# A change to a kernel

A Trainium2 kernel in Tile for eight cores. Each change is traced through the code before it is run; then its result is given, and at the end why.

## The inputs

From the reference program:

~~~python
D_MODEL = 1024
BATCH = 1
SEQ = 1024
DEPTH = 1
N_META = 16
D_INNER = 2 * D_MODEL
D_ATTN = D_INNER // 4
D_CONV = D_INNER // 4
D_SSM = D_INNER // 2
ATTN_HEADS = 4
ATTN_QK_DIM = D_ATTN // (2 * ATTN_HEADS)
ATTN_V_DIM = 2 * ATTN_QK_DIM
SCONV_WIDTH = 3
SSM_HEAD_DIM = 64
SSM_HEADS = D_SSM // SSM_HEAD_DIM
SSM_GROUPS = 4
SSM_STATE = 128
SSM_CONV_WIDTH = 4
SSM_CONV_DIM = D_SSM + 2 * SSM_GROUPS * SSM_STATE
CHUNK = 128
N_PAD = CHUNK - N_META
NORM_EPS = 1e-5
MASK_VALUE = -1e30
IN_SPLIT_SIZES = (D_ATTN, D_ATTN, D_ATTN, D_ATTN,
                  D_CONV, D_CONV, D_CONV, D_CONV,
                  D_SSM, SSM_CONV_DIM, SSM_HEADS)
N_IN = sum(IN_SPLIT_SIZES)
IN_SPLIT_POINTS = tuple(int(s) for s in np.cumsum(IN_SPLIT_SIZES)[:-1])
kernel_name = "hybrid_diffattn_shortconv_ssd_meta"
_drawn_inputs = setup_float32
def setup_float32(seed: int = 0) -> dict:
    key = jax.random.key(0)
    ks = jax.random.split(key, 16)
    nrm = jax.random.normal
    dt0 = jnp.exp(jax.random.uniform(ks[11], (DEPTH, SSM_HEADS), minval=math.log(1e-3), maxval=math.log(1e-1)))
    return {
        "x": nrm(ks[0], (BATCH, SEQ, D_MODEL), jnp.float32),
        "meta_tokens": nrm(ks[1], (N_META, D_MODEL), jnp.float32),
        "norm_w": 1.0 + 0.02 * nrm(ks[2], (DEPTH, D_MODEL), jnp.float32),
        "w_in": nrm(ks[3], (DEPTH, D_MODEL, N_IN), jnp.float32) * D_MODEL ** -0.5,
        "w_out": nrm(ks[4], (DEPTH, D_INNER, D_MODEL), jnp.float32) * D_INNER ** -0.5,
        "attn_lambda": 0.1 * nrm(ks[5], (DEPTH, 4, ATTN_QK_DIM), jnp.float32),
        "attn_norm_w": 1.0 + 0.02 * nrm(ks[6], (DEPTH, ATTN_V_DIM), jnp.float32),
        "sconv_w": nrm(ks[7], (DEPTH, SCONV_WIDTH, D_CONV), jnp.float32) * SCONV_WIDTH ** -0.5,
        "ssm_conv_w": nrm(ks[8], (DEPTH, SSM_CONV_WIDTH, SSM_CONV_DIM), jnp.float32) * SSM_CONV_WIDTH ** -0.5,
        "ssm_conv_b": 0.02 * nrm(ks[9], (DEPTH, SSM_CONV_DIM), jnp.float32),
        "ssm_a_log": jnp.log(jax.random.uniform(ks[10], (DEPTH, SSM_HEADS), minval=1.0, maxval=16.0)),
        "ssm_dt_bias": dt0 + jnp.log(-jnp.expm1(-dt0)),
        "ssm_d": 1.0 + 0.02 * nrm(ks[12], (DEPTH, SSM_HEADS), jnp.float32),
        "ssm_norm_w": 1.0 + 0.02 * nrm(ks[13], (DEPTH, D_SSM), jnp.float32),
        "final_norm_w": 1.0 + 0.02 * nrm(ks[14], (D_MODEL,), jnp.float32),
    }
def setup_float32(seed=0):
    import zlib
    import numpy as np
    out = dict(_drawn_inputs(seed))
    spreads = {}
    factors = {'norm_w': 2.699,
     'attn_lambda': 23.9,
     'attn_norm_w': 64.0,
     'ssm_conv_b': 29.152,
     'ssm_d': 64.0,
     'ssm_norm_w': 39.976,
     'final_norm_w': 8.251}
    for name, (base, spread) in spreads.items():
        noise = np.random.default_rng([zlib.crc32(name.encode()), seed]).standard_normal(out[name].shape)
        drawn = base * np.exp(spread * noise) if base else spread * noise
        out[name] = __import__('jax').numpy.asarray(drawn.astype(out[name].dtype))
    for name, factor in factors.items():
        out[name] = (out[name] * factor).astype(out[name].dtype)
    return out
def setup_inputs():
    return {k: jnp.asarray(v).astype(jnp.bfloat16) for k, v in setup_float32(0).items()}
~~~

## The kernel

This version passes the check below.

~~~python
import numpy as np
import ml_dtypes
from concourse import mybir
import concourse.bass as bass
from concourse.libnrt import get_dma_mask_from_physical, logical_to_physical_core_id
from concourse.replica_groups import PhysicalAddress
ALU = mybir.AluOpType
AF = mybir.ActivationFunctionType
AX = mybir.AxisListType
bf = mybir.dt.bfloat16
f32 = mybir.dt.float32
ds = bass.ds
G8 = [list(range(8))]
POOL = mybir.EngineType.Pool
EPS = 1e-5
def input_shard_spec():
    grp = ("core_b", "hbm")
    return {
        "sconv_w": (None, None, grp),
        "ssm_a_log": (None, grp),
        "ssm_dt_bias": (None, grp),
        "ssm_d": (None, grp),
        "ssm_norm_w": (None, grp),
    }
def _consts():
    i = np.arange(128)
    ident = np.eye(128)
    tri = (i[:, None] <= i[None, :]).astype(np.float64)
    ones = np.ones((128, 128))
    seg = np.where(i[:, None] <= i[None, :], 0.0, -1e30)
    packs = []
    for h in range(2):
        causal = np.where(i[None, :] <= i[:, None], 0.0, -1e30)
        am = np.zeros((128, 512))
        if h == 0:
            am[:, 256:384] = causal
            am[:, 384:512] = -1e30
        else:
            am[:, 384:512] = causal
        sel = np.zeros((128, 16))
        for j in range(16):
            sel[(16 * h) + j, j] = 1.0
        hc = np.zeros((128, 2))
        hc[:, 0] = h
        hc[:16, 1] = 1.0 - h
        packs.append(np.concatenate([sel, hc, am], axis=1))
    fold = (i[:, None] % 64 == i[None, :] % 64).astype(np.float64)
    fixed = np.concatenate([ident, tri, ones, seg, fold], axis=1)
    return fixed.astype(ml_dtypes.bfloat16), np.stack(packs).astype(ml_dtypes.bfloat16)
def _peer(arm, r):
    lg = arm.logical - arm.logical % 8 + r
    ph = logical_to_physical_core_id(lg, arm.node_id_4, trn_type="TRN2")
    return PhysicalAddress.from_phys(ph, node_id=arm.node_id_4)
def _mask(arm, t):
    return get_dma_mask_from_physical(arm.pa.phys, t.phys)
def kernel(tc, ins, outs):
    nc = tc.nc
    out = outs[0]
    pid = nc.partition_id()
    hh = pid // 4
    p = pid % 4
    w_in = ins["w_in"][0]
    x = ins["x"][0]
    V, S, P, T = nc.vector, nc.scalar, nc.gpsimd, nc.tensor
    cfix, cvar = _consts()
    cfd = nc.inline_tensor(cfix)
    cvd = nc.inline_tensor(cvar)
    def after(later, earlier):
        tc.add_manual_dep(
            later.ins,
            earlier.ins.name,
            mybir.DependencyInfo(mybir.DependencyClass.NoSync, mybir.DependencyReason.DATA),
            reason="issue order",
        )
    last_in = {}
    def cmm(key, *a, **k):
        i = T.matmul(*a, skip_group_check=True, **k)
        if key in last_in:
            after(i, last_in[key])
        last_in[key] = i
        return i
    with tc.sbuf_pool(name="sb", bufs=1) as sb, tc.sbuf_pool(name="wk", bufs=2) as wk, \
            tc.psum_pool(name="mm", bufs=3) as pm, tc.psum_pool(name="at", bufs=4) as pat, tc.psum_pool(name="yy", bufs=1) as py, \
            tc.tile_pool(name="dr", bufs=1, space=bass.MemoryType.DRAM) as dram:
        def st(shape, dt, name):
            return sb.tile(shape, dt, name=name)
        def mmt(dt=f32):
            return pm.tile([128, 512 if dt == f32 else 1024], dt, name="mm")
        def att():
            return pat.tile([128, 512], f32, name="at")
        def accs():
            return py.tile([128, 512], f32, name="acc")
        cst = st([128, 640], bf, "cst")
        csv = st([128, 18 + 512], bf, "csv")
        D = st([128, 2, 8, 512], bf, "D")
        two = lambda a, i: D[:, a, i:i + 2, :].rearrange("q a c -> q (a c)")
        hx = [two(0, 2 * t) for t in range(4)]
        hal = two(1, 0)[0:32, :]
        pnw = st([8, 128], bf, "pnw")
        prow = st([10, 512], bf, "prow")
        bc8 = st([128, 8], bf, "bc8")
        lamb = st([128, 256], bf, "lamb")
        nc.scalar.dma_start(out=cst[:], in_=cfd[:, :])
        nc.scalar.dma_start(out=pnw[:], in_=ins["norm_w"][0].rearrange("(k c) -> k c", c=128))
        S.preload_act_table_set("natural_log_exp_and_others")
        P.dma_start(out=hal[0:16, :], in_=ins["meta_tokens"][:, :])
        P.dma_start(out=hal[16:32, :], in_=x[496:512, :])
        P.dma_start(out=bc8[:, 0:4], in_=ins["ssm_dt_bias"][0].partition_broadcast(128))
        P.dma_start(out=bc8[:, 4:8], in_=ins["ssm_a_log"][0].partition_broadcast(128))
        for t in range(4):
            nc.sync.dma_start(out=hx[t], in_=x[ds(hh * 512 + 128 * t, 128), :])
        nc.sync.dma_start(out=csv[:], in_=cvd[ds(hh, 1), :, :].rearrange("o p c -> (o p) c"))
        def wload(name, off, n, parts=None):
            t = st([128, 8, n], bf, name)
            c0 = 0
            for o, m in parts or [(off, n)]:
                nc.sync.dma_start(out=t[:, :, c0:c0 + m], in_=w_in[:, ds(o, m)].rearrange("(k q) c -> q k c", q=128))
                c0 += m
            return t
        wv = wload("wv", 0, 132, [(p * 128 + 1024, 128), (p * 4 + 7168, 4)])
        wk_ = wload("wk_", p * 128 + 512, 128)
        wq = wload("wq", p * 128, 128)
        wg = wload("wg", p * 128 + 1536, 128)
        wb = wload("wb", p * 128 + 6144, 128)
        wx = wload("wx", p * 256 + 5120, 256)
        cw = ins["ssm_conv_w"][0]
        cb_ = ins["ssm_conv_b"]
        V.memset(prow[:], 0.0)
        nc.sync.dma_start(out=prow[0:4, 0:256], in_=cw[:, ds(p * 256, 256)])
        nc.sync.dma_start(out=prow[0:4, 256:512].rearrange("j (s c) -> j s c", s=2),
                          in_=cw[:, 1024:2048].rearrange("j (s c) -> j s c", s=2)[:, :, ds(p * 128, 128)])
        cbrow = st([1, 3, 128], bf, "cbrow")
        for dst in (prow[4:5, 0:256], cbrow[:, 0:2, :].rearrange("o b c -> o (b c)")):
            nc.sync.dma_start(out=dst, in_=cb_[:, ds(p * 256, 256)])
        nc.sync.dma_start(out=prow[4:5, 256:512].rearrange("j (s c) -> j s c", s=2),
                          in_=cb_[:, 1024:2048].rearrange("j (s c) -> j s c", s=2)[:, :, ds(p * 128, 128)])
        P.dma_start(out=cbrow[:, 2, :], in_=cb_[:, ds(p * 128 + 1536, 128)])
        P.dma_start(out=prow[5:8, 0:128], in_=ins["sconv_w"][0])
        P.dma_start(out=prow[8:9, 0:128], in_=ins["attn_norm_w"][0:1, :])
        P.dma_start(out=prow[8:9, 128:384], in_=ins["ssm_norm_w"][:, :])
        P.dma_start(out=prow[9:10, 0:256].rearrange("o (a r) -> o a r", a=4), in_=ins["ssm_d"][0:1, :].unsqueeze(2).to_broadcast([1, 4, 64]))
        nc.sync.dma_start(out=lamb[:], in_=ins["attn_lambda"][0].rearrange("a b -> (a b)").partition_broadcast(128))
        wc = wload("wc", p * 128 + 6656, 128)
        wcc = wload("wcc", p * 128 + 2560, 128)
        wch = wload("wch", p * 128 + 3072, 128)
        wgc = wload("wgc", p * 128 + 3584, 128)
        wcb = wload("wcb", p * 128 + 2048, 128)
        wz = wload("wz", p * 256 + 4096, 256)
        wo = [st([128, 4, 1024], bf, f"wo{i}") for i in range(4)]
        def load_wo(i, gate):
            V.tensor_copy(wo[i][0:1, 0, 0:1], gate)
            nc.sync.dma_start(out=wo[i][:], in_=ins["w_out"][0][512 * i:512 * i + 512, :].rearrange("(k q) c -> q k c", q=128))
        xres = st([128, 2, 512], bf, "xres")
        fnw = st([128, 512], bf, "fnw")
        for n in range(2):
            for k in range(2):
                nc.sync.dma_start(out=xres[64 * n:64 * n + 64, k, :], in_=x[ds(pid * 64 + hh * 256 + 256 * k, 64), 512 * n:512 * n + 512])
            nc.sync.dma_start(out=fnw[64 * n:64 * n + 64, :], in_=ins["final_norm_w"][512 * n:512 * n + 512].partition_broadcast(64))
        ident = cst[:, 0:128]
        tri = cst[:, 128:256]
        ones = cst[:, 256:384]
        segm = cst[:, 384:512]
        sel = csv[:, 0:16]
        amask = csv[:, 18:530]
        eps = st([128, 1], f32, "eps")
        V.memset(eps[:], EPS)
        one = st([128, 1], f32, "one")
        V.memset(one[:], 1.0)
        KV0 = st([128, 1168], bf, "KV0")
        KV1 = st([128, 1024], bf, "KV1")
        def kcols(c):
            return KV0[:, c:] if c < 528 else KV1[:, c - 528:]
        def vchunk(j):
            if j == 0:
                return KV0[:, 1040:1168]
            t = KV0 if j < 5 else KV1
            o = 528 + 128 * (j - 1) if j < 5 else 512 + 128 * (j - 5)
            return t[:, o:o + 128]
        QG = st([128, 2, 2, 2, 128], bf, "QG")
        Sin = st([128, 256], f32, "Sin")
        YAd = st([128, 2, 4, 64], bf, "YAd")
        YCd = st([128, 4, 2, 64], bf, "YCd")
        YSd = st([128, 2, 4, 2, 64], bf, "YSd")
        KVl = st([128, 1168], bf, "KVl")
        V.memset(KVl[:, 1040:1168], 0.0)
        vl = lambda t: KVl[:, 1040:1168] if t == 0 else KVl[:, 400 + 128 * t:528 + 128 * t]
        QGl = st([128, 2, 2, 2, 128], bf, "QGl")
        raw = [st([128, 531], bf, f"raw{b}") for b in range(4)]
        for b in range(4):
            P.memset(raw[b][:, 0:3], 0.0)
        onesrow = st([1, 512], bf, "onesrow")
        P.memset(onesrow[:], 1.0)
        wrm = st([128, 512], bf, "wrm")
        V.memset(wrm[:], 0.0)
        def warm(n):
            ps = mmt()
            for i in range(n):
                T.matmul(ps[:], lhsT=wrm[:, 0:128], rhs=wrm[:], start=True, stop=True)
        HALF = [(0, 272), (272, 256)]
        def proj528(w, co=0):
            res = []
            for c0, n in HALF:
                ps = mmt()
                for k in range(8):
                    T.matmul(ps[:, 0:n], lhsT=w[:, k, co:co + 128], rhs=uT[:, k, c0:c0 + n], start=(k == 0), stop=(k == 7))
                res.append((ps, c0, n))
            return res
        def proj512(w, co=0):
            ps = mmt()
            for k in range(8):
                T.matmul(ps[:], lhsT=w[:, k, co:co + 128], rhs=uT[:, k, 16:528], start=(k == 0), stop=(k == 7))
            return ps
        uT = st([128, 8, 528], bf, "uT")
        ss = st([128, 5], f32, "ss")
        lr = st([128, 5], f32, "lr")
        rr = st([128, 5], f32, "rr")
        nw = st([128, 8], f32, "nw")
        dtr = st([128, 5, 4], f32, "dtr")
        P.memset(dtr[:], 0.0)
        cols = [(0, 16)] + [(16 + 128 * t, 128) for t in range(4)]
        srcs = [hal] + hx
        rows_ = lambda t: 32 if t == 0 else 128
        def sumsq(t, e):
            src, R = srcs[t], rows_(t)
            junk = two(1, (2, 4, 6, 2, 4)[t])
            if e is V:
                V.tensor_tensor_reduce(out=junk[:R], in0=src, in1=src, scale=1.0, scalar=0.0,
                                       op0=ALU.mult, op1=ALU.add, accum_out=ss[:R, t:t + 1])
            else:
                S.activation(out=junk[:R], in_=src, func=AF.Square, accum_out=ss[:R, t:t + 1])
        def rinv(t):
            R = rows_(t)
            S.activation(out=lr[:R, t:t + 1], in_=ss[:R, t:t + 1], func=AF.Ln, scale=1.0 / 1024, bias=eps[:R])
            S.activation(out=rr[:R, t:t + 1], in_=lr[:R, t:t + 1], func=AF.Exp, scale=-0.5)
        def norm_t(t):
            src, R = srcs[t], rows_(t)
            dg = wk.tile([128, 128], bf, name="dg")
            c0, n = cols[t]
            V.tensor_scalar(out=dg[:R, 0:n], in0=sel[0:32, :] if t == 0 else ident, scalar1=rr[:R, t:t + 1], scalar2=None, op0=ALU.mult)
            for g in range(2):
                pu = mmt()
                for j in range(4):
                    k = 4 * g + j
                    T.matmul(pu[:, n * j:n * j + n], lhsT=src[:, 128 * k:128 * k + 128], rhs=dg[:R, 0:n], start=True, stop=True)
                V.tensor_tensor(out=uT[:, 4 * g:4 * g + 4, c0:c0 + n],
                                in0=pu[:, 0:4 * n].rearrange("q (k c) -> q k c", k=4),
                                in1=nw[:, 4 * g:4 * g + 4].unsqueeze(2).to_broadcast([128, 4, n]), op=ALU.mult)
        vps = {}
        def vproj(t):
            c0, n = cols[t]
            ps = vps[t] = att()
            for k in range(8):
                T.matmul(ps[0:n, 0:132], lhsT=uT[:, k, c0:c0 + n], rhs=wv[:, k, :], start=(k == 0), stop=(k == 7))
        def vevac(t):
            n = cols[t][1]
            ps = vps[t]
            S.copy(out=vl(t)[0:n, :], in_=ps[0:n, 0:128])
            V.tensor_tensor(out=dtr[0:n, t, :], in0=ps[0:n, 128:132], in1=bc8[0:n, 0:4], op=ALU.add)
        with tc.manual_schedule(engines={mybir.EngineType.PE, mybir.EngineType.Activation, mybir.EngineType.DVE}):
            warm(7)
            sumsq(1, S)
            sumsq(2, V)
            pt = mmt(bf)
            T.transpose(pt[:, 0:8], pnw[:], ident[0:8, 0:8])
            V.tensor_copy(nw[:], pt[:, 0:8])
            rinv(1)
            norm_t(1)
            warm(2)
            rinv(2)
            sumsq(3, S)
            rinv(3)
            norm_t(2)
            warm(2)
            sumsq(4, S)
            rinv(4)
            norm_t(3)
            vproj(1)
            sumsq(0, S)
            rinv(0)
            norm_t(4)
            vproj(2)
            norm_t(0)
            vevac(1)
            vproj(3)
            vevac(2)
            vproj(4)
            vevac(3)
            vevac(4)
            def khalf(c0, n):
                ps = mmt()
                for k in range(8):
                    T.matmul(ps[:, 0:n], lhsT=wk_[:, k, :], rhs=uT[:, k, c0:c0 + n], start=(k == 0), stop=(k == 7))
                V.tensor_copy(out=KVl[:, c0:c0 + n], in_=ps[:, 0:n])
            khalf(272, 256)
            vproj(0)
            vevac(0)
            khalf(0, 272)
        ps = proj512(wq)
        S.activation(out=QGl[:, :, 0, :, :], in_=ps[:].rearrange("q (s e c) -> q e s c", s=2, e=2), func=AF.Copy, scale=0.125)
        pt2 = mmt(bf)
        for b in range(4):
            T.transpose(pt2[:, 10 * b:10 * b + 10], prow[:, 128 * b:128 * b + 128], ident[0:10, 0:10])
        par = st([128, 4, 10], f32, "par")
        V.tensor_copy(par[:].rearrange("q b r -> q (b r)"), pt2[:, 0:40])
        cwp = lambda b, j: par[:, b, j:j + 1]
        cbp = lambda b: par[:, b, 4:5]
        sw5 = st([128, 3], f32, "sw5")
        V.tensor_scalar(out=sw5[:], in0=par[:, 0, 5:8], scalar1=0.5, scalar2=None, op0=ALU.mult)
        anw = st([128, 1], f32, "anw")
        V.tensor_scalar(out=anw[:], in0=par[:, 0, 8:9], scalar1=0.4, scalar2=None, op0=ALU.mult)
        snw = st([128, 2], f32, "snw")
        V.tensor_scalar(out=snw[:], in0=par[:, 1:3, 8], scalar1=0.125, scalar2=None, op0=ALU.mult)
        d2 = st([128, 2], f32, "d2")
        V.tensor_scalar(out=d2[:], in0=par[:, 0:2, 9], scalar1=2.0, scalar2=None, op0=ALU.mult)
        dgw = st([128, 3, 4, 128], bf, "dgw")
        for b in range(3):
            for j in range(4):
                P.tensor_scalar(out=dgw[:, b, j, :], in0=ident, scalar1=cwp((0, 1, 3)[b], j), scalar2=None, op0=ALU.mult)
        hcol = st([128, 2], f32, "hcol")
        P.tensor_copy(hcol[:], csv[:, 16:18])
        dt = st([128, 5, 4], f32, "dt")
        ax = st([128, 20], f32, "ax")
        dtr2 = dtr[:].rearrange("q t d -> q (t d)")
        V.scalar_tensor_tensor(out=ax[:], in0=dtr2, scalar=-1.0, in1=dtr2, op0=ALU.mult, op1=ALU.max)
        S.activation(out=ax[:], in_=ax[:], func=AF.Exp, scale=-1.0)
        ln_dt = S.activation(out=ax[:], in_=ax[:], func=AF.Ln, bias=one[:])
        V.scalar_tensor_tensor(out=dt[:].rearrange("q t d -> q (t d)"), in0=dtr2, scalar=0.0, in1=ax[:], op0=ALU.max, op1=ALU.add)
        V.tensor_scalar(out=dt[:, 0, :], in0=dt[:, 0, :], scalar1=hcol[:, 1:2], scalar2=None, op0=ALU.mult)
        ea = st([128, 4], f32, "ea")
        after(S.activation(out=ea[:], in_=bc8[:, 4:8], func=AF.Exp), ln_dt)
        adt = st([128, 5, 4], f32, "adt")
        V.scalar_tensor_tensor(out=adt[:], in0=dt[:], scalar=-1.0, in1=ea[:].unsqueeze(1).to_broadcast([128, 5, 4]), op0=ALU.mult, op1=ALU.mult)
        ahl = st([128, 2, 20], bf, "ahl")
        adt2 = adt[:].rearrange("q t d -> q (t d)")
        V.tensor_copy(ahl[:, 0, :], adt2)
        V.tensor_tensor(out=ahl[:, 1, :], in0=adt2, in1=ahl[:, 0, :], op=ALU.subtract)
        dth = st([128, 5, 4], f32, "dth")
        V.tensor_scalar(out=dth[:], in0=dt[:], scalar1=0.5, scalar2=None, op0=ALU.mult)
        pa = mmt()
        for i, (m, c) in enumerate(((tri, 0), (ones, 20))):
            for s in range(2):
                cmm("acum", pa[:, c:c + 20], lhsT=m, rhs=ahl[:, s, :], start=(i == 0 and s == 0), stop=(i == 1 and s == 1))
        at = st([128, 2, 5, 4], f32, "at")
        V.tensor_copy(at[:].rearrange("q a t d -> q (a t d)"), pa[:, 0:40])
        pT = mmt()
        for s in range(2):
            cmm("acT", pT[0:16, 0:128], lhsT=ahl[:, s, 4:20], rhs=tri, start=(s == 0), stop=(s == 1))
        acT = st([16, 128], f32, "acT")
        V.tensor_copy(acT[:], pT[0:16, 0:128])
        acD = dram.tile([16, 128], f32, name="acD")
        rw = D[:, 0].rearrange("q a c -> q (a c)").bitcast(f32).rearrange("q (t c) -> q t c", t=4)
        nc.sync.dma_start(out=acD[:], in_=acT[:])
        nc.sync.dma_start(out=rw.rearrange("q t c -> q (t c)"), in_=acD[:].rearrange("r c -> (r c)").partition_broadcast(128))
        nacum = st([128, 5, 4], f32, "nacum")
        V.tensor_scalar(out=nacum[:], in0=at[:, 0], scalar1=-1.0, scalar2=None, op0=ALU.mult)
        dec = st([128, 5, 4], f32, "dec")
        S.activation(out=dec[:], in_=at[:, 1], func=AF.Exp)
        ws = st([128, 2, 5, 4], f32, "ws")
        suf = st([128, 5, 4], f32, "suf")
        V.tensor_copy(suf[:, 4, :], at[:, 1, 4, :])
        for t in (3, 2, 1, 0):
            V.tensor_tensor(out=suf[:, t, :], in0=suf[:, t + 1, :], in1=at[:, 1, t, :], op=ALU.add)
        V.tensor_tensor(out=ws[:, 0], in0=at[:, 1], in1=nacum[:], op=ALU.add)
        V.tensor_tensor(out=ws[:, 1], in0=suf[:], in1=nacum[:], op=ALU.add)
        S.activation(out=ws[:], in_=ws[:], func=AF.Exp)
        V.tensor_tensor(out=ws[:], in0=ws[:], in1=dth[:].unsqueeze(1).to_broadcast([128, 2, 5, 4]), op=ALU.mult)
        ps = proj512(wg)
        th = wk.tile([128, 512], f32, name="th")
        a = S.activation(out=th[:], in_=ps[:], func=AF.Tanh, scale=0.5)
        after(a, ln_dt)
        tanhs = [a]
        t1 = st([128, 512], bf, "t1")
        g_op = V.scalar_tensor_tensor(out=t1[:], in0=th[:], scalar=1.0, in1=ps[:], op0=ALU.add, op1=ALU.mult)
        V.tensor_copy(out=QGl[:, :, 1, :, :], in_=t1[:].rearrange("q (s e c) -> q e s c", s=2, e=2))
        with tc.collective(replica_groups=G8, shared_outs=[KV0[:], KV1[:], QG[:], Sin[:], YAd[:], YCd[:], YSd[:], D[:]], sems=11,
                           alternate_barrier_sems=True) as cc:
            sA, sB, sC = cc.sems[:3]
            sT, sS, sD = cc.sems[3:5], cc.sems[5:7], cc.sems[7:11]
            def send(arm, dst, src, r, sem):
                t = _peer(arm, r)
                cc.remote_dma(dst, src, remote_sem=sem, pid=t.pnc, routing_id=t.rid, dma_engine_mask=_mask(arm, t))
            for arm in tc.SwitchCoreId([POOL], n=128):
                me = arm.logical % 8
                h, mate = me >> 2, me ^ 4
                for r in (mate, me):
                    if h == 0:
                        send(arm, KV0[:], KVl[:], r, sA)
                    else:
                        send(arm, KV1[:], KVl[:, 16:1040], r, sA)
                    send(arm, QG[:, h], QGl[:, r >> 2], r, sA)
            cc.wait_inc(sA, 48, acquire=[KV0[:], KV1[:], QG[:]], expected_ns=2500)
            for i in (2, 3):
                load_wo(i, QG[0:1, 1, 1, 1, 0:1])
            XS = st([128, 2, 528], bf, "XS")
            BT = st([128, 528], bf, "BT")
            CT = st([128, 512], bf, "CT")
            def proj_raw(b, w, co=0):
                for ps, c0, n in proj528(w, co):
                    S.copy(out=raw[b][:, 3 + c0:3 + c0 + n], in_=ps[:, 0:n])
            def conv_pe(b, dst, spans, i):
                for c0, n, o0 in spans:
                    ps = mmt()
                    for j in range(4):
                        T.matmul(ps[:, 0:n], lhsT=dgw[:, i, j, :], rhs=raw[b][:, c0 + j:c0 + j + n], start=(j == 0), stop=False)
                    T.matmul(ps[:, 0:n], lhsT=cbrow[:, i, :], rhs=onesrow[:, 0:n], start=False, stop=True)
                    th = wk.tile([128, 512], f32, name="th")
                    tanhs.append(S.activation(out=th[:, 0:n], in_=ps[:, 0:n], func=AF.Tanh, scale=0.5))
                    V.scalar_tensor_tensor(out=dst[:, o0:o0 + n], in0=th[:, 0:n], scalar=1.0, in1=ps[:, 0:n], op0=ALU.add, op1=ALU.mult)
            def conv_dve(b, dst, c0, n):
                acc = st([128, 528], bf, "acc")
                V.tensor_scalar(out=acc[:, 0:n], in0=raw[b][:, c0:c0 + n], scalar1=cwp(b, 0), scalar2=cbp(b), op0=ALU.mult, op1=ALU.add)
                for j in range(1, 4):
                    V.scalar_tensor_tensor(out=acc[:, 0:n], in0=raw[b][:, c0 + j:c0 + j + n], scalar=cwp(b, j), in1=acc[:, 0:n], op0=ALU.mult, op1=ALU.add)
                th = st([128, 528], f32, "thb")
                tanhs.append(S.activation(out=th[:, 0:n], in_=acc[:, 0:n], func=AF.Tanh, scale=0.5))
                V.scalar_tensor_tensor(out=dst[:, 0:n], in0=th[:, 0:n], scalar=1.0, in1=acc[:, 0:n], op0=ALU.add, op1=ALU.mult)
            xb = st([128, 5, 384], bf, "xb")
            xdt = st([128, 5, 256], bf, "xdt")
            xdc = st([128, 5, 256], bf, "xdc")
            xen = st([128, 5, 256], bf, "xen")
            def token_major(t):
                c0, n = cols[t]
                pt = mmt(bf)
                for b in range(2):
                    T.transpose(pt[0:n, 128 * b:128 * b + 128], XS[:, b, c0:c0 + n], ident)
                T.transpose(pt[0:n, 256:384], BT[:, c0:c0 + n], ident)
                S.copy(out=xb[0:n, t, :], in_=pt[0:n, 0:384])
                xv = xb[0:n, t, 0:256].rearrange("q (d c) -> q d c", d=4)
                def mul(dst, wgt, e=V):
                    e.tensor_tensor(out=dst[0:n, t, :].rearrange("q (d c) -> q d c", d=4), in0=xv,
                                    in1=wgt.unsqueeze(2).to_broadcast([n, 4, 64]), op=ALU.mult)
                mul(xen, ws[0:n, 1, t, :], V if t == 4 else P)
                if t < 4:
                    mul(xdc, ws[0:n, 0, t, :])
                if t > 0:
                    mul(xdt, dth[0:n, t, :])
            Send = st([128, 256], f32, "Send")
            def end_state():
                pse = mmt()
                for t in range(5):
                    n = cols[t][1]
                    cmm("send", pse[:, 0:256], lhsT=xb[0:n, t, 256:384], rhs=xen[0:n, t, :], start=(t == 0), stop=(t == 4))
                S.copy(out=Send[:], in_=pse[:, 0:256])
            def exchange_b():
                for arm in tc.SwitchCoreId([POOL], n=128):
                    me = arm.logical % 8
                    send(arm, Sin[:], Send[:], me ^ 4, sB)
                cc.wait_inc(sB, 8, acquire=[Sin[:]], expected_ns=2000)
            SL = [st([128, 256], f32, f"SL{t}") for t in range(4)]
            Pf = [st([128, 256], f32, f"Pf{t}") for t in range(4)]
            Pb = [st([128, 256], bf, f"Pb{t}") for t in range(4)]
            def states():
                for t in range(4):
                    n = cols[t][1]
                    if t % 2 == 0:
                        ps = mmt()
                    T.matmul(ps[:, 256 * (t % 2):256 * (t % 2) + 256], lhsT=xb[0:n, t, 256:384], rhs=xdc[0:n, t, :], start=True, stop=True)
                    if t % 2:
                        for u in (t - 1, t):
                            S.copy(out=SL[u][:], in_=ps[:, 256 * (u % 2):256 * (u % 2) + 256])
            def prev_states():
                for t in range(4):
                    if t == 0:
                        V.scalar_tensor_tensor(out=Pf[0][:], in0=Sin[:], scalar=hcol[:, 0:1], in1=SL[0][:], op0=ALU.mult, op1=ALU.add)
                    else:
                        P.tensor_tensor(out=Pf[t][:].rearrange("q (d c) -> q d c", d=4), in0=Pf[t - 1][:].rearrange("q (d c) -> q d c", d=4),
                                        in1=dec[:, t, :].unsqueeze(2).to_broadcast([128, 4, 64]), op=ALU.mult)
                        P.tensor_tensor(out=Pf[t][:], in0=Pf[t][:], in1=SL[t][:], op=ALU.add)
                    P.tensor_copy(Pb[t][:], Pf[t][:])
            CB = st([128, 512], bf, "CB")
            def cb_mat():
                pcb = mmt()
                for t in range(4):
                    cmm("cb", pcb[:, 128 * t:128 * t + 128], lhsT=BT[:, 16 + 128 * t:144 + 128 * t], rhs=CT[:, 128 * t:128 * t + 128], start=True, stop=True)
                S.copy(out=CB[:], in_=pcb[:])
            M = [st([128, 4, 128], bf, f"M{t}") for t in range(4)]
            CE = [st([128, 4, 128], bf, f"CE{t}") for t in range(4)]
            pin = [None]
            def rows(t):
                after(S.activation(out=CE[t][:].rearrange("q d c -> q (d c)"), in_=rw[:, t, :], func=AF.Exp), pin[0])
                r4 = rw[:, t, :].rearrange("q (d c) -> q d c", d=4)
                P.tensor_tensor(out=r4, in0=r4, in1=segm.unsqueeze(1).to_broadcast([128, 4, 128]), op=ALU.add)
            def ce_mul(t):
                P.tensor_tensor(out=CE[t][:], in0=CE[t][:].rearrange("q d c -> q (d c)").rearrange("q (d c) -> q d c", d=4),
                                in1=CT[:, 128 * t:128 * t + 128].unsqueeze(1).to_broadcast([128, 4, 128]), op=ALU.mult)
            def lmat(t):
                for d in range(4):
                    S.activation(out=M[t][:, d, :], in_=rw[:, t, 128 * d:128 * d + 128], func=AF.Exp, bias=nacum[:, t + 1, d:d + 1])
            def m_mul(t):
                V.tensor_tensor(out=M[t][:], in0=M[t][:], in1=CB[:, 128 * t:128 * t + 128].unsqueeze(1).to_broadcast([128, 4, 128]), op=ALU.mult)
            prod = st([128, 528], bf, "prod")
            ccs = st([128, 528], bf, "ccs")
            sc = st([128, 512], bf, "sc")
            gcs = st([128, 512], bf, "gcs")
            YC = st([128, 4, 2, 64], bf, "YC")
            def conv_c():
                for ps, c0, n in proj528(wcc):
                    S.copy(out=ccs[:, c0:c0 + n], in_=ps[:, 0:n])
            def conv_h():
                for ps, c0, n in proj528(wch):
                    V.tensor_tensor(out=prod[:, c0:c0 + n], in0=ps[:, 0:n], in1=ccs[:, c0:c0 + n], op=ALU.mult)
                V.tensor_scalar(out=sc[:], in0=prod[:, 14:526], scalar1=sw5[:, 0:1], scalar2=None, op0=ALU.mult)
                for j in (1, 2):
                    V.scalar_tensor_tensor(out=sc[:], in0=prod[:, 14 + j:526 + j], scalar=sw5[:, j:j + 1], in1=sc[:], op0=ALU.mult, op1=ALU.add)
            def conv_g():
                ps = proj512(wgc)
                th = wk.tile([128, 512], f32, name="th")
                tanhs.append(S.activation(out=th[:], in_=ps[:], func=AF.Tanh, scale=0.5))
                V.scalar_tensor_tensor(out=gcs[:], in0=th[:], scalar=1.0, in1=ps[:], op0=ALU.add, op1=ALU.mult)
            def conv_b():
                ps = proj512(wcb)
                V.tensor_tensor(out=gcs[:], in0=ps[:], in1=gcs[:], op=ALU.mult)
                v4 = lambda a: a[:].rearrange("q (k j c) -> q k j c", k=2, j=4)
                V.tensor_tensor(out=YC[:].rearrange("q j k c -> q k j c"), in0=v4(sc), in1=v4(gcs), op=ALU.mult)
            def exchange_c():
                for arm in tc.SwitchCoreId([POOL], n=128):
                    me = arm.logical % 8
                    h = me >> 2
                    for j in range(4):
                        send(arm, YCd[:, me & 3], YC[:, j], 4 * h + j, sC)
                cc.wait_inc(sC, 64, acquire=[YCd[:]], expected_ns=2000)
            zs = st([128, 2, 512], bf, "zs")
            def zgate(b):
                ps = proj512(wz, 128 * b)
                th = wk.tile([128, 512], f32, name="th")
                tanhs.append(S.activation(out=th[:], in_=ps[:], func=AF.Tanh, scale=0.5))
                V.scalar_tensor_tensor(out=zs[:, b, :], in0=th[:], scalar=1.0, in1=ps[:], op0=ALU.add, op1=ALU.mult)
            mx = st([128, 8, 4], f32, "mx")
            sm = st([128, 8, 4], f32, "sm")
            ri = st([128, 8], f32, "ri")
            PIECES = [[(0, 272)], [(0, 272), (272, 256)], [(0, 272), (272, 512)], [(0, 272), (272, 256), (528, 512)]]
            banks, Pms, dgs, aTs = {}, {}, {}, {}
            def score(s, m):
                pieces = PIECES[s]
                np_ = len(pieces)
                u = 2 * s + m
                for i, (c, n) in enumerate(pieces):
                    ps = att()
                    banks[i] = ps
                    key = f"S{s}{m}{i}"
                    lastp = i == np_ - 1
                    sub = [(c, 256), (c + 256, 256)] if (c, n) == (272, 512) else [(c, n)]
                    for q, (c1, n1) in enumerate(sub):
                        cmm(key, ps[:, c1 - c:c1 - c + n1], lhsT=QG[64 * m:64 * m + 64, s >> 1, 0, s & 1, :],
                            rhs=kcols(c1)[64 * m:64 * m + 64, 0:n1], start=(q == 0), stop=(q == len(sub) - 1))
                Pm = Pms[s, m] = wk.tile([128, 1040], bf, name=f"Pm{m}")
                for i in range(np_):
                    n = pieces[i][1]
                    if i < np_ - 1:
                        V.tensor_reduce(out=mx[:, u, i:i + 1], in_=banks[i][:, 0:n], axis=AX.X, op=ALU.max)
                    else:
                        msk = wk.tile([128, 512], f32, name="rb")
                        V.tensor_tensor_reduce(out=msk[:, 0:n], in0=banks[i][:, 0:n], in1=amask[:, 512 - n:512], scale=1.0, scalar=-3e38,
                                               op0=ALU.add, op1=ALU.max, accum_out=mx[:, u, i:i + 1])
                        banks[i] = msk
                V.tensor_reduce(out=mx[:, u, 3:4], in_=mx[:, u, 0:np_], axis=AX.X, op=ALU.max, negate=True)
                nm = mx[:, u, 3:4]
                for i in range(np_):
                    c, n = pieces[i]
                    pin[0] = S.activation(out=Pm[:, c:c + n], in_=banks[i][:, 0:n], func=AF.Exp, bias=nm, accum_out=sm[:, u, i:i + 1])
                lsum = sm[:, u, 0:1]
                if np_ > 1:
                    V.tensor_reduce(out=sm[:, u, 3:4], in_=sm[:, u, 0:np_], axis=AX.X, op=ALU.add)
                    lsum = sm[:, u, 3:4]
                V.reciprocal(out=ri[:, u:u + 1], in_=lsum)
                dgm = dgs[s, m] = wk.tile([128, 128], bf, name=f"dgm{m}")
                V.tensor_scalar(out=dgm[:], in0=ident, scalar1=ri[:, u:u + 1], scalar2=(lsc, nlsc)[m][:], op0=ALU.mult, op1=ALU.mult)
            CH = [[(0, 16)] + [(16 + 128 * j, 128) for j in range(2 * (s + 1))] for s in range(4)]
            def at_t(s):
                chunks = CH[s]
                aT = aTs[s] = wk.tile([128, 9, 128], bf, name="aT")
                for g0 in range(0, len(chunks), 4):
                    grp = chunks[g0:g0 + 4]
                    ps = att()
                    for jj, (c, n) in enumerate(grp):
                        for m in range(2):
                            cmm(f"aT{s}{g0}", ps[0:n, 128 * jj:128 * jj + 128], lhsT=Pms[s, m][:, c:c + n], rhs=dgs[s, m][:],
                                start=(m == 0), stop=(m == 1))
                    if g0 == 0:
                        V.tensor_copy(out=aT[0:16, 0, :], in_=ps[0:16, 0:128])
                        S.copy(out=aT[:, 1:len(grp), :].rearrange("q k c -> q (k c)"), in_=ps[:, 128:128 * len(grp)])
                    else:
                        e = S.copy
                        e(out=aT[:, g0:g0 + len(grp), :].rearrange("q k c -> q (k c)"), in_=ps[:, 0:128 * len(grp)])
            po = accs()
            pcol = lambda s: 256 * (s & 1) + 128 * (s >> 1)
            def pv(s):
                for j, (c, n) in enumerate(CH[s]):
                    cmm("po", po[:, pcol(s):pcol(s) + 128], lhsT=vchunk(j)[0:n, :], rhs=aTs[s][0:n, j, :], start=(j == 0), stop=(j == len(CH[s]) - 1))
            lj = st([128, 64], f32, "lj")
            ls = st([128, 2], f32, "ls")
            for i in range(2):
                lop = V.tensor_tensor_reduce(out=lj[:], in0=lamb[:, 128 * i:128 * i + 64], in1=lamb[:, 128 * i + 64:128 * i + 128],
                                       scale=1.0, scalar=0.0, op0=ALU.mult, op1=ALU.add, accum_out=ls[:, i:i + 1])
                after(lop, g_op)
            S.activation(out=ls[:], in_=ls[:], func=AF.Exp)
            nlam = st([128, 1], f32, "nlam")
            V.tensor_tensor(out=nlam[:], in0=ls[:, 1:2], in1=ls[:, 0:1], op=ALU.subtract)
            V.tensor_scalar(out=nlam[:], in0=nlam[:], scalar1=-0.2, scalar2=None, op0=ALU.add)
            lsc = st([128, 1], f32, "lsc")
            V.scalar_tensor_tensor(out=lsc[:], in0=nlam[:], scalar=-1.0, in1=nlam[:], op0=ALU.mult, op1=ALU.max)
            V.tensor_scalar(out=lsc[:], in0=lsc[:], scalar1=1.0, scalar2=None, op0=ALU.max)
            V.reciprocal(out=lsc[:], in_=lsc[:])
            nlsc = st([128, 1], f32, "nlsc")
            V.tensor_tensor(out=nlsc[:], in0=nlam[:], in1=lsc[:], op=ALU.mult)
            thr = st([128, 1], f32, "thr")
            V.scalar_tensor_tensor(out=thr[:], in0=lsc[:], scalar=3.4028234e38, in1=lsc[:], op0=ALU.mult, op1=ALU.mult)
            epl = st([128, 1], f32, "epl")
            V.scalar_tensor_tensor(out=epl[:], in0=lsc[:], scalar=EPS, in1=lsc[:], op0=ALU.mult, op1=ALU.mult)
            V.tensor_scalar(out=epl[:], in0=epl[:], scalar1=1e-36, scalar2=None, op0=ALU.max)
            ysd = {}
            def yssd(t):
                k = t >> 1
                if t & 1 == 0:
                    ysd[k] = mmt()
                y = ysd[k]
                for b in range(2):
                    c = 256 * b + 128 * (t & 1)
                    for d in range(2):
                        hd = 2 * b + d
                        cmm(f"y{k}", y[64 * d:64 * d + 64, c:c + 128], lhsT=xdt[:, t + 1, 64 * hd:64 * hd + 64], rhs=M[t][:, hd, :], start=True, stop=False)
                    for d in range(2):
                        hd = 2 * b + d
                        cmm(f"y{k}", y[64 * d:64 * d + 64, c:c + 128], lhsT=Pb[t][:, 64 * hd:64 * hd + 64], rhs=CE[t][:, hd, :], start=False, stop=True)
            def exp_ln(dst, ps, n, scale, bias):
                a = S.activation(out=dst, in_=ps, func=AF.Ln, scale=scale, bias=bias)
                after(a, ld)
                S.activation(out=dst, in_=dst, func=AF.Exp, scale=-0.5)
            YA = st([128, 2, 2, 128], bf, "YA")
            def att_final(k):
                c = 256 * k
                sq = wk.tile([128, 512], bf, name="sq")
                S.activation(out=sq[:, 0:256], in_=po[:, c:c + 256], func=AF.Square)
                pss = mmt()
                T.matmul(pss[:, 0:256], lhsT=ones, rhs=sq[:, 0:256], start=True, stop=True)
                pg = wk.tile([128, 256], f32, name="pg")
                V.scalar_tensor_tensor(out=pg[:].rearrange("q (b c) -> q b c", b=2), in0=po[:, c:c + 256].rearrange("q (b c) -> q b c", b=2),
                                       scalar=anw[:], in1=QG[:, :, 1, k, :], op0=ALU.mult, op1=ALU.mult)
                rb = wk.tile([128, 512], f32, name="rb")
                exp_ln(rb[:, 0:256], pss[:, 0:256], 256, 1.0 / 128, epl[:])
                V.scalar_tensor_tensor(out=pg[:], in0=pss[:, 0:256], scalar=thr[:], in1=pg[:], op0=ALU.is_le, op1=ALU.mult)
                V.tensor_tensor(out=YA[:, k].rearrange("q b c -> q (b c)"), in0=pg[:], in1=rb[:, 0:256], op=ALU.mult)
                for arm in tc.SwitchCoreId([POOL], n=128):
                    me = arm.logical % 8
                    e = me >> 2
                    for b in range(2):
                        for f in range(2):
                            send(arm, YAd[:, k, me & 3, :], YA[:, k, b, 64 * f:64 * f + 64], 4 * b + 2 * e + f, sT[k])
                    t = _peer(arm, me)
                    inc = sum(bin(get_dma_mask_from_physical(_peer(arm, 4 * ((me >> 1) & 1) + q).phys, t.phys)).count("1") for q in range(4))
                    cc.wait_inc(sT[k], inc, acquire=[YAd[:, k]], expected_ns=2000)
            YS = st([128, 2, 4, 2, 64], bf, "YS")
            yu = [st([128, 512], bf, f"yu{k}") for k in range(2)]
            uu = [st([128, 512], bf, f"uu{k}") for k in range(2)]
            def ssd_gate(k):
                for b in range(2):
                    V.scalar_tensor_tensor(out=yu[k][:, 256 * b:256 * b + 256], in0=XS[:, b, 16 + 256 * k:272 + 256 * k], scalar=d2[:, b:b + 1],
                                           in1=ysd[k][:, 256 * b:256 * b + 256], op0=ALU.mult, op1=ALU.add)
                V.tensor_tensor(out=uu[k][:].rearrange("q (b c) -> q b c", b=2), in0=yu[k][:].rearrange("q (b c) -> q b c", b=2),
                                in1=zs[:, :, 256 * k:256 * k + 256], op=ALU.mult)
            def ssd_final(k):
                sq = wk.tile([128, 512], bf, name="sq")
                S.activation(out=sq[:], in_=uu[k][:], func=AF.Square)
                pss = mmt()
                for b in range(2):
                    T.matmul(pss[:, 0:256], lhsT=ones, rhs=sq[:, 256 * b:256 * b + 256], start=(b == 0), stop=(b == 1))
                rb = wk.tile([128, 512], f32, name="rb")
                exp_ln(rb[:, 0:256], pss[:, 0:256], 256, 1.0 / (256 * 64), eps[:])
                for b in range(2):
                    V.scalar_tensor_tensor(out=YS[:, k, :, b, :], in0=uu[k][:, 256 * b:256 * b + 256].rearrange("q (j c) -> q j c", j=4), scalar=snw[:, b:b + 1],
                                           in1=rb[:, 0:256].rearrange("q (j c) -> q j c", j=4), op0=ALU.mult, op1=ALU.mult)
                for arm in tc.SwitchCoreId([POOL], n=128):
                    me = arm.logical % 8
                    h = me >> 2
                    for j in range(4):
                        send(arm, YSd[:, k, me & 3], YS[:, k, j], 4 * h + j, sS[k])
                cc.wait_inc(sS[k], 64, acquire=[YSd[:, k]], expected_ns=2000)
            hps = []
            fold = st([128, 128], f32, "fold")
            P.tensor_copy(fold[:], cst[:, 512:640])
            def out_first(k):
                hps.append(mmt())
                cmm(f"h{k}", hps[k][:], lhsT=ident, rhs=xres[:, k, :], start=True, stop=False)
            def out_blocks(k, blocks, last=False):
                for i, (lh, wi, wj) in enumerate(blocks):
                    for n in range(2):
                        cmm(f"h{k}", hps[k][64 * n:64 * n + 64, :], lhsT=lh, rhs=wo[wi][:, wj, 512 * n:512 * n + 512], start=False,
                            stop=(last and i == len(blocks) - 1))
            bc_ = [[(YCd[:, q, k, :], 1, q) for q in range(4)] for k in range(2)]
            ba_ = [[(YAd[:, k, q, :], 0, q) for q in range(4)] for k in range(2)]
            bs_ = [[(YSd[:, k, q, b, :], 2 + (2 * q + b) // 4, (2 * q + b) % 4) for q in range(4) for b in range(2)] for k in range(2)]
            fs = st([128, 2], f32, "fs")
            fr = st([128, 2], f32, "fr")
            fin = [st([128, 512], bf, f"fin{k}") for k in range(2)]
            ov = out[0].rearrange("(h k j q) (n f) -> k n q h j f", h=2, k=2, j=4, n=2)
            hfs = {}
            def out_sq(k):
                hf = hfs[k] = wk.tile([128, 512], bf, name="hf")
                fj = wk.tile([128, 512], f32, name="rb")
                S.activation(out=fj[:], in_=hps[k][:], func=AF.Square, accum_out=fs[:, k:k + 1])
                V.tensor_tensor(out=hf[:], in0=hps[k][:], in1=fnw[:], op=ALU.mult)
            def out_final(k):
                hf = hfs[k]
                pf = mmt()
                T.matmul(pf[:, 0:1], lhsT=fold[:], rhs=fs[:, k:k + 1], start=True, stop=True)
                exp_ln(fr[:, k:k + 1], pf[:, 0:1], 1, 1.0 / 1024, eps[:])
                V.tensor_scalar(out=fin[k][:], in0=hf[:], scalar1=fr[:, k:k + 1], scalar2=None, op0=ALU.mult)
                for arm in tc.SwitchCoreId([POOL], n=128):
                    me = arm.logical % 8
                    if me:
                        send(arm, D[:, k, me, :], fin[k][:], 0, sD[2 * k + (me >> 2)])
                    else:
                        t = _peer(arm, 0)
                        for h in range(2):
                            inc = sum(bin(get_dma_mask_from_physical(_peer(arm, r).phys, t.phys)).count("1") for r in range(4 * h + 1 - h, 4 * h + 4))
                            cc.wait_inc(sD[2 * k + h], inc, acquire=[D[:, k, 4 * h:4 * h + 4]], expected_ns=2500 + 800 * h)
                with tc.If(pid == 0):
                    qs = (nc.sync, nc.scalar) if k else (nc.sync, nc.sync)
                    for n in range(2):
                        qs[n].dma_start(out=ov[k, n, :, 0, 0, :], in_=fin[k][64 * n:64 * n + 64, :])
                    for h in range(2):
                        for n in range(2):
                            qs[n].dma_start(out=ov[k, n, :, h, 1 - h:4, :], in_=D[64 * n:64 * n + 64, k, 4 * h + 1 - h:4 * h + 4, :])
            with tc.manual_schedule(engines={mybir.EngineType.PE}):
                proj_raw(2, wb)
                conv_dve(2, BT, 0, 528)
                proj_raw(0, wx, 0)
                proj_raw(1, wx, 128)
                conv_pe(0, XS[:, 0, :], [(0, 272, 0), (272, 256, 272)], 0)
                conv_pe(1, XS[:, 1, :], [(0, 272, 0), (272, 256, 272)], 1)
                score(0, 0)
                score(0, 1)
                proj_raw(3, wc)
                score(2, 0)
                rows(0)
                lmat(0)
                token_major(0)
                token_major(1)
                at_t(0)
                conv_pe(3, CT, [(16, 512, 0)], 2)
                rows(1)
                lmat(1)
                score(2, 1)
                rows(2)
                lmat(2)
                token_major(2)
                token_major(3)
                zgate(0)
                pv(0)
                token_major(4)
                score(1, 0)
                rows(3)
                lmat(3)
                at_t(2)
                end_state()
                exchange_b()
                for i in (1, 0):
                    load_wo(i, Sin[0:1, 0:1])
                conv_c()
                cb_mat()
                score(1, 1)
                for t in range(4):
                    ce_mul(t)
                    m_mul(t)
                zgate(1)
                pv(2)
                conv_h()
                states()
                prev_states()
                at_t(1)
                conv_g()
                ld = S.preload_act_table_set("natural_log_exp_and_others")
                for tz in tanhs:
                    after(ld, tz)
                score(3, 0)
                pv(1)
                yssd(0)
                yssd(1)
                ssd_gate(0)
                score(3, 1)
                att_final(0)
                yssd(2)
                yssd(3)
                ssd_gate(1)
                ssd_final(0)
                conv_b()
                exchange_c()
                at_t(3)
                out_first(0)
                out_blocks(0, ba_[0])
                pv(3)
                ssd_final(1)
                out_blocks(0, bs_[0])
                out_first(1)
                att_final(1)
                out_blocks(0, bc_[0], True)
                out_sq(0)
                out_blocks(1, bs_[1][:4])
                out_final(0)
                out_blocks(1, bs_[1][4:])
                out_blocks(1, bc_[1])
                out_blocks(1, ba_[1], True)
                out_sq(1)
                out_final(1)
~~~

## The check

Each version is built for the chip and then run in the instruction-level simulator with its race detector on. The run must end, and the outputs must be finite and agree with the reference within bounds. A version can fail by a data race, a semaphore race, a deadlock, NaN or inf, wrong values, a read of memory that it has not written, or a refusal by the build. The simulator fills memory that was never written with NaN and refuses most reads of bytes that still belong to an earlier tile. Tile gives a tile its slot at its first write; tiles of one tag take their slots in the order in which the code first writes them, while other ready work may be reordered; a deadlock over slots is found when the kernel is built. The race detector takes semaphore waits and drains, with what follows from them, as order. Queue order serves between TensorE's matmuls and transposes, except in the row-tile case below; on another engine it does not order a compute instruction's write after an earlier compute instruction's read, whatever the distance. It also counts as data races, when nothing orders them, two engines on one PSUM bank and 32-partition quadrant, reads included; two matmuls from different row tiles of one tiling mode into one bank and quadrant; and two Pool instructions in which different Q7 cores both read or both write the same 16 partitions, the cores being counted from each operand's start partition. A wait on an engine's compute instruction covers its earlier compute instructions. Most reads of SBUF or PSUM bytes last written under another tensor's name are refused, padding included.

## Change 1, to the kernel above

~~~diff
--- before.py
+++ after.py
@@ -110,17 +110,21 @@
         for t in range(4):
             nc.sync.dma_start(out=hx[t], in_=x[ds(hh * 512 + 128 * t, 128), :])
         nc.sync.dma_start(out=csv[:], in_=cvd[ds(hh, 1), :, :].rearrange("o p c -> (o p) c"))
-        def wload(name, off, n, parts=None):
-            t = st([128, 8, n], bf, name)
+        wA = st([128, 4128], bf, "wA")
+        def wload(name, off, n, parts=None, wa=None):
+            if wa is None:
+                t = st([128, 8, n], bf, name)
+            else:
+                t = wA[:, wa:wa + 8 * n].rearrange("q (k c) -> q k c", k=8)
             c0 = 0
             for o, m in parts or [(off, n)]:
                 nc.sync.dma_start(out=t[:, :, c0:c0 + m], in_=w_in[:, ds(o, m)].rearrange("(k q) c -> q k c", q=128))
                 c0 += m
             return t
-        wv = wload("wv", 0, 132, [(p * 128 + 1024, 128), (p * 4 + 7168, 4)])
-        wk_ = wload("wk_", p * 128 + 512, 128)
-        wq = wload("wq", p * 128, 128)
-        wg = wload("wg", p * 128 + 1536, 128)
+        wv = wload("wv", 0, 132, [(p * 128 + 1024, 128), (p * 4 + 7168, 4)], wa=0)
+        wk_ = wload("wk_", p * 128 + 512, 128, wa=1056)
+        wq = wload("wq", p * 128, 128, wa=2080)
+        wg = wload("wg", p * 128 + 1536, 128, wa=3104)
         wb = wload("wb", p * 128 + 6144, 128)
         wx = wload("wx", p * 256 + 5120, 256)
         cw = ins["ssm_conv_w"][0]
@@ -149,7 +153,7 @@
         wo = [st([128, 4, 1024], bf, f"wo{i}") for i in range(4)]
         def load_wo(i, gate):
             V.tensor_copy(wo[i][0:1, 0, 0:1], gate)
-            nc.sync.dma_start(out=wo[i][:], in_=ins["w_out"][0][512 * i:512 * i + 512, :].rearrange("(k q) c -> q k c", q=128))
+            after(nc.sync.dma_start(out=wo[i][:], in_=ins["w_out"][0][512 * i:512 * i + 512, :].rearrange("(k q) c -> q k c", q=128)), rw_dma)
         xres = st([128, 2, 512], bf, "xres")
         fnw = st([128, 512], bf, "fnw")
         for n in range(2):
@@ -315,7 +319,7 @@
         dgw = st([128, 3, 4, 128], bf, "dgw")
         for b in range(3):
             for j in range(4):
-                P.tensor_scalar(out=dgw[:, b, j, :], in0=ident, scalar1=cwp((0, 1, 3)[b], j), scalar2=None, op0=ALU.mult)
+                V.tensor_scalar(out=dgw[:, b, j, :], in0=ident, scalar1=cwp((0, 1, 3)[b], j), scalar2=None, op0=ALU.mult)
         hcol = st([128, 2], f32, "hcol")
         P.tensor_copy(hcol[:], csv[:, 16:18])
         dt = st([128, 5, 4], f32, "dt")
@@ -348,9 +352,8 @@
         acT = st([16, 128], f32, "acT")
         V.tensor_copy(acT[:], pT[0:16, 0:128])
         acD = dram.tile([16, 128], f32, name="acD")
-        rw = D[:, 0].rearrange("q a c -> q (a c)").bitcast(f32).rearrange("q (t c) -> q t c", t=4)
+        rw = wA[:, 0:4096].bitcast(f32).rearrange("q (t c) -> q t c", t=4)
         nc.sync.dma_start(out=acD[:], in_=acT[:])
-        nc.sync.dma_start(out=rw.rearrange("q t c -> q (t c)"), in_=acD[:].rearrange("r c -> (r c)").partition_broadcast(128))
         nacum = st([128, 5, 4], f32, "nacum")
         V.tensor_scalar(out=nacum[:], in0=at[:, 0], scalar1=-1.0, scalar2=None, op0=ALU.mult)
         dec = st([128, 5, 4], f32, "dec")
@@ -369,6 +372,7 @@
         a = S.activation(out=th[:], in_=ps[:], func=AF.Tanh, scale=0.5)
         after(a, ln_dt)
         tanhs = [a]
+        rw_dma = nc.sync.dma_start(out=rw.rearrange("q t c -> q (t c)"), in_=acD[:].rearrange("r c -> (r c)").partition_broadcast(128))
         t1 = st([128, 512], bf, "t1")
         g_op = V.scalar_tensor_tensor(out=t1[:], in0=th[:], scalar=1.0, in1=ps[:], op0=ALU.add, op1=ALU.mult)
         V.tensor_copy(out=QGl[:, :, 1, :, :], in_=t1[:].rearrange("q (s e c) -> q e s c", s=2, e=2))
@@ -475,7 +479,7 @@
                 S.copy(out=CB[:], in_=pcb[:])
             M = [st([128, 4, 128], bf, f"M{t}") for t in range(4)]
             CE = [st([128, 4, 128], bf, f"CE{t}") for t in range(4)]
-            pin = [None]
+            pin = [tanhs[0]]
             def rows(t):
                 after(S.activation(out=CE[t][:].rearrange("q d c -> q (d c)"), in_=rw[:, t, :], func=AF.Exp), pin[0])
                 r4 = rw[:, t, :].rearrange("q (d c) -> q d c", d=4)
@@ -728,29 +732,29 @@
                 proj_raw(1, wx, 128)
                 conv_pe(0, XS[:, 0, :], [(0, 272, 0), (272, 256, 272)], 0)
                 conv_pe(1, XS[:, 1, :], [(0, 272, 0), (272, 256, 272)], 1)
+                rows(0)
+                lmat(0)
                 score(0, 0)
                 score(0, 1)
+                rows(1)
+                lmat(1)
                 proj_raw(3, wc)
                 score(2, 0)
-                rows(0)
-                lmat(0)
+                rows(2)
+                lmat(2)
                 token_major(0)
                 token_major(1)
                 at_t(0)
                 conv_pe(3, CT, [(16, 512, 0)], 2)
-                rows(1)
-                lmat(1)
                 score(2, 1)
-                rows(2)
-                lmat(2)
+                rows(3)
+                lmat(3)
                 token_major(2)
                 token_major(3)
                 zgate(0)
                 pv(0)
                 token_major(4)
                 score(1, 0)
-                rows(3)
-                lmat(3)
                 at_t(2)
                 end_state()
                 exchange_b()
~~~

### Trace

1. Hunks in order.
 - `wA = st([128, 4128], bf, "wA")` is added. `wload` gains `wa`, and `wv`, `wk_`, `wq`, `wg` become views of `wA` at columns 0, 1056, 2080, 3104.
 - The `load_wo` DMA gets an issue-order edge after `rw_dma`.
 - The twelve `dgw` scalings move from `P` to `V`.
 - `rw` becomes `wA[:, 0:4096]` bitcast to f32 instead of `D[:, 0]`, and its DMA moves below the `wg` tanh.
 - `pin` starts as `[tanhs[0]]`.
 - All four `rows`/`lmat` pairs move earlier in the final sequence. No semaphore or PSUM tile is added.

2. Shapes and space. `wv` takes 8·132 = 1056 columns, so it ends at 1056. `wk_` ends at 1056+1024 = 2080, `wq` at 3104, `wg` at 4128, the tile's width. No two views overlap and none runs out. The bytes are 8256 per partition; the four old tiles held 2112+3·2048 = 8256. SBUF use does not grow. `rw` takes 4096 bf16 = 2048 f32 = 4·512, which fits `"q (t c) -> q t c", t=4` and the 16·128 = 2048 broadcast elements of `acD`. It starts on a 4-byte boundary.

3. Do the loads still land where the matmuls read? `wload` writes `t[:, :, c0:c0 + m]`; for `wv`, c0 is 0 then 128, with row pitch 132 inside the view. `vproj` reads `wv[:, k, :]`, the same view. `proj512(wg)` reads `wg[:, k, 0:128]` at wA columns 3104+128k, last 4000..4127. Everything read is written first under the name `wA`.

4. Does the `rw` DMA overwrite weights still needed? It covers columns 0..4095: all of `wv`, `wk_`, `wq` and nearly all of `wg`. Readers in code order: `vproj(1..4)`, `khalf(272, 256)`, `vproj(0)`, `khalf(0, 272)`, `proj512(wq)`, `proj512(wg)`. The DMA statement `rw_dma = nc.sync.dma_start(out=rw...` comes after `a = S.activation(... func=AF.Tanh ...)`, thus after `ps = proj512(wg)`. At the old place it would have preceded the `wg` matmuls and destroyed them. At the new place every matmul reading `wA` is an earlier access of the same tile, so Tile gives the DMA a write-after-read wait on TensorE. That wait is a real semaphore. The four load DMAs are earlier writes to the same tile; the matmuls waited for them, and the DMA also carries its write-after-write dependencies. None of the views is read later: the later projections use `wb`, `wx`, `wc`, `wcc`, `wch`, `wgc`, `wcb`, `wz`, all separate tiles.

5. Is the source ready? `acD` is written by `nc.sync.dma_start(out=acD[:], in_=acT[:])`, still above. Two DMAs on one queue are not ordered by the queue, as the Trainium skill's page on DMA states, but `acD` is a DRAM tile, so the read gets a completion wait on the write.

6. Names. `load_wo` uses `rw_dma` before that line in the text, yet it is a closure: its first call is `for i in (2, 3)` inside the collective, after the assignment. Both DMAs sit on the sync queue, so the no-sync edge has one queue to order. Can this edge close a cycle? `rw_dma` depends on `acT` and on the `wg` matmuls, none of which needs `wo` or the first exchange. It cannot.

7. `pin = [tanhs[0]]` runs after `tanhs = [a]`. For `rows(0)` the edge is Exp after `a`. The subsequent `score(0, 1)` sets `pin[0]`, used by `rows(1)`; `score(2, 0)` serves `rows(2)`, `score(2, 1)` serves `rows(3)`. Each earlier instruction exists when named; without the new initial value `rows(0)` would have received None.

8. Rows data flow at t=0: ACT writes `CE[0]` from `rw[:, 0, :]`, Pool adds `segm` in place, ACT reads `rw` into `M[0]` with bias `nacum[:, 1, d]`. The in-place add must follow the Exp, and `lmat` the add; both are tracked on `wA`. At t=3 columns 1536..2047 in f32 are used, disjoint from t=0..2. `ce_mul` and `m_mul` stay after `conv_pe(3, CT, ...)` and `cb_mat()`, so `CT` and `CB` are written before them. `CE` and `M` have a tile per t, so earlier writing takes no slot from anyone.

9. Could ACT block the first exchange by waiting early on Pool? `lmat(0)` waits for the Pool add, which may sit behind `cc.wait_inc(sA, 48, ...)`. The sends need `KVl` and `QGl`. The gate half of `QGl` needs tanh `a`; Exp of `rows(0)` is pinned after `a`, and `lmat(0)` follows through the add. So ACT has issued `a` before it can stall there, and `QGl`'s last copy is on `V`. The same holds on all eight cores, so the sends precede every such wait.

10. `dgw` on VectorE: bf16 `ident`, an f32 `[128, 1]` scalar from `par`, a bf16 SBUF output, all at partition 0: legal, with one tensor input. It is read only by `conv_pe`, through tracked tiles. `hcol` remains on Pool.

11. What was lost with `D`? Local uses of `D[:, 0]` before `out_final` now end with the `norm_t` reads and the `sumsq` reads. Remote writes arrive in `out_final`, much later; previously `rw` was still accessed there inside the collective. The hazard shrinks. `out_final` reads slots 1..3 and 4..7, all sent by peers, unchanged.

12. Activation tables: `rows` and `lmat` use Exp. `ld` still follows every entry in `tanhs`, and `exp_ln` follows `ld`. According to the Trainium skill's ScalarE page, exp and tanh share one set, so an Exp among the tanhs is served, and exp is in the log set too. No value changes.

13. Weighing: no fault found. The riskiest new access is the `rw` DMA over `wg`; its placement below `ps = proj512(wg)`, in the one tile `wA`, closes it. Left over is unprinted scheduler behaviour with the earlier `rows`. The forecast is a pass.

Verdict before the run: it passes the check (chance of passing: 90 in 100).

### Result

The version passed the check.

## Why change 1 passed

A near version produced NaN or inf:

~~~text
concourse.bass_interp.WorkerFailure: Worker process crashed during simulation: 1 (exit code 1), 2 (exit code 1), 3 (exit code 1), 4 (exit code 1), 5 (exit code 1), 6 (exit code 1), 7 (exit code 1), 8 (exit code 1)
Worker 1 raised bass_rust.NonfiniteError: the PE array's copy of I-486's weights has 256 nan elements, 1.5625%
(The other workers' errors are in this exception's `raised`, and on stderr.)
~~~

From that version to this one:

~~~diff
--- before.py
+++ after.py
@@ -154,5 +154,5 @@
         def load_wo(i, gate):
             V.tensor_copy(wo[i][0:1, 0, 0:1], gate)
-            nc.sync.dma_start(out=wo[i][:], in_=ins["w_out"][0][512 * i:512 * i + 512, :].rearrange("(k q) c -> q k c", q=128))
+            after(nc.sync.dma_start(out=wo[i][:], in_=ins["w_out"][0][512 * i:512 * i + 512, :].rearrange("(k q) c -> q k c", q=128)), rw_dma)
         xres = st([128, 2, 512], bf, "xres")
         fnw = st([128, 512], bf, "fnw")
@@ -355,5 +355,4 @@
         rw = wA[:, 0:4096].bitcast(f32).rearrange("q (t c) -> q t c", t=4)
         nc.sync.dma_start(out=acD[:], in_=acT[:])
-        nc.sync.dma_start(out=rw.rearrange("q t c -> q (t c)"), in_=acD[:].rearrange("r c -> (r c)").partition_broadcast(128))
         nacum = st([128, 5, 4], f32, "nacum")
         V.tensor_scalar(out=nacum[:], in0=at[:, 0], scalar1=-1.0, scalar2=None, op0=ALU.mult)
@@ -374,4 +373,5 @@
         after(a, ln_dt)
         tanhs = [a]
+        rw_dma = nc.sync.dma_start(out=rw.rearrange("q t c -> q (t c)"), in_=acD[:].rearrange("r c -> (r c)").partition_broadcast(128))
         t1 = st([128, 512], bf, "t1")
         g_op = V.scalar_tensor_tensor(out=t1[:], in0=th[:], scalar=1.0, in1=ps[:], op0=ALU.add, op1=ALU.mult)
~~~

The easiest place to break is the reuse of `wA`. `rw = wA[:, 0:4096]` covers `wv`, `wk_`, `wq` and 992 of the 1024 columns of `wg`, which starts at 3104. In the passing version `rw_dma` stands after `ps = proj512(wg)`, the last reader of these weights in code order, so Tile orders the DMA after every matmul that reads `wA`.

In the near version the same DMA stood right after the `acD` store, before `proj512(wg)`. By Tile's code-order dependency rule, the `wg` matmuls then read what the DMA had written: float32 sums viewed as bf16. The low half of a float32 can be any 16 bits, a NaN pattern included. The message fits: 256 NaN of 128·128 = 16384 weights is 1.5625%, two whole columns, as a `partition_broadcast` gives every partition the same values. I-486 is likely a matmul of `proj512(wg)`; the message does not name it.

In the kernel before the change `rw` lay in `D[:, 0]` and `wg` had its own tile, so the early DMA hit no weights. The deciding rule comes from the code and Tile's tracking of dependencies in code order.

On a chip. No chip run of this version is shown, and a pass in the simulator leaves that open.

The trace in hindsight. Step 4 decided it: it found that the DMA covers nearly all of `wg`, that the old place "would have preceded the `wg` matmuls", and that the new place follows `ps = proj512(wg)`. The near version's NaN supports this. Its "The four load DMAs" is a miscount: `wv` is loaded in two parts, so five DMAs write `wA`; Tile tracks each of them, and the conclusion stands.

Step 9 is false in "the Pool add, which may sit behind `cc.wait_inc(sA, 48, ...)`": `cc.wait_inc` executes nothing by default and holds no engine; later accesses to the acquired buffers wait, and `rw` is not among them. Its conclusion of no block stands without that wait.

The pass settles the doubt of step 13 about the earlier `rows`, which rested on unprinted scheduler behaviour, for the simulator only.

To carry over. When several weight tiles are packed into one tile whose bytes are later reused, check that the reusing write stands in code after the last matmul that reads any of the views it covers, partly covered ones too.
